# A change to a kernel

A Trainium2 kernel in raw Bass. Each change is traced through the code before it is run; then its result is given, and at the end why.

## The inputs

From the reference program:

~~~python
D_MODEL = 1024
BATCH = 1
SEQ = 256
DEPTH = 1
N_META = 16
CHUNK = 128
PAD = CHUNK - N_META
CONF_WIDTH = D_MODEL
CONF_KERNEL = 31
SSM_INNER = 2 * D_MODEL
SSM_HEAD_DIM = 64
SSM_HEADS = SSM_INNER // SSM_HEAD_DIM
SSM_GROUPS = 4
SSM_STATE = 128
SSM_CONV = 7
XBC_WIDTH = SSM_INNER + 2 * SSM_GROUPS * SSM_STATE
N_BRANCHES = 2
N_EXPERTS = 16
CAPACITY_FACTOR = 2
EXPERT_FF = 2 * D_MODEL
OFF_CONF = 0
OFF_Z = OFF_CONF + 2 * CONF_WIDTH
OFF_XBC = OFF_Z + SSM_INNER
OFF_DT = OFF_XBC + XBC_WIDTH
OFF_GATE = OFF_DT + 2 * SSM_HEADS
IN_WIDTH = OFF_GATE + N_BRANCHES * D_MODEL
EPS = 1e-6
GLA_HEADS = 4
GLA_DK = 64
GLA_DV = 128
GLA_GATE_RANK = 16
GLA_GATE_TEMP = 16.0
GLA_CHUNK = 64
SWA_HEADS = 8
SWA_KV_HEADS = 2
SWA_HEAD_DIM = 64
SWA_WINDOW = 128
SWA_BLOCK = 128
PEER_HEADS = 8
PEER_N_KEYS = 128
PEER_N_EXPERTS = PEER_N_KEYS * PEER_N_KEYS
PEER_QUERY_DIM = 256
PEER_TOPK = 16
PEER_TOKEN_BLOCK = 128
RMS_EPS = 1e-6
GLA_QK_WIDTH = GLA_HEADS * GLA_DK
def setup_inputs(seed=0):
    out = dict(first_inputs(seed))
    for name, value in second_inputs(seed + 1).items():
        if name != "x":
            out[name + "_2"] = value
    return out
def setup_inputs(seed=0):
    import zlib
    import numpy as np
    out = dict(_drawn_inputs(seed))
    spreads = {}
    factors = {'b_conf_dw': 3.736,
     'conf_ln_g': 6.147,
     'conf_ln_b': 6.094,
     'b_ssm_conv': 3.054,
     'ssm_d': 6.537,
     'w_ssm_norm': 4.605,
     'w_norm_ffn': 3.852,
     'norm1_g_2': 7.273,
     'norm2_g_2': 64.0,
     'b_gla_alpha_2': 8.0,
     'gla_norm_g_2': 24.645,
     'swa_sinks_2': 40.28,
     'swa_norm_g_2': 64.0,
     'final_g_2': 8.111}
    for name, (base, spread) in spreads.items():
        noise = np.random.default_rng([zlib.crc32(name.encode()), seed]).standard_normal(out[name].shape)
        drawn = base * np.exp(spread * noise) if base else spread * noise
        out[name] = __import__('jax').numpy.asarray(drawn.astype(out[name].dtype))
    for name, factor in factors.items():
        out[name] = (out[name] * factor).astype(out[name].dtype)
    return out
~~~

## The kernel

This version passes the check below. Parts that the changes do not touch are left out, as marked.

~~~python
from contextlib import ExitStack
import concourse.bass as bass
from concourse import mybir
P = 128
F32 = mybir.dt.float32
F32R = mybir.dt.float32r
U32 = mybir.dt.uint32
ACT = mybir.ActivationFunctionType
ALU = mybir.AluOpType
AX_X = mybir.AxisListType.X
D = 1024
KT = D // P
SEQ = 256
META = 16
T = META + SEQ
TT = ((0, 128), (128, 128), (256, T - 256))
EPS = 1e-6
CONF_TAPS = 31
CONF_PAD = CONF_TAPS // 2
SSM_TAPS = 7
SSM_PAD = SSM_TAPS // 2
INNER = 2 * D
HEADS = 32
HEAD_DIM = INNER // HEADS
GROUPS = 4
IT = INNER // P
XT = IT + 2 * GROUPS
OFF_G = D
OFF_Z = 2 * D
OFF_XBC = OFF_Z + INNER
OFF_DT = OFF_XBC + XT * P
OFF_GATE = OFF_DT + 2 * HEADS
EXPERTS = 16
CAP = 2 * T // EXPERTS
FF = 2 * D
FT = FF // P
FIRST = 1
RING = 4
SLOT = 4096
NEG = -1.0e30
SMALL = {}
# ... lines 42 to 47 left out
SMALL_COLS = sum(n for _, n in SMALL.values())
class Chain:
    def __init__(self, sem):
        self.sem, self.n = sem, 0
    def step(self, ins):
        ins.then_inc(self.sem, 1)
        self.n += 1
        return self.n
    def link(self, eng, ins):
        self.step(ins)
        eng.wait_ge(self.sem, self.n)
class Weights:
    def __init__(self, slots, arrived):
        self.slots, self.arrived = slots, arrived
        self.loads = [0] * RING
        self.units = []
        self.ready = []
        self.freed = {}
    def add(self, src, a, b):
        slot = len(self.units) % RING
        self.loads[slot] += 1
        self.ready.append((self.arrived[slot], 16 * self.loads[slot]))
        self.units.append((src, a, b))
    def add_expert(self, u, expert_in):
        self.ready.append((expert_in[u], 16))
        self.units.append((None, u, 0))
    def add_columns(self, w, c0, n, kt=KT):
        return self.add(w.rearrange("(k p) n -> p k n", p=P)[:, :, c0:c0 + n], kt, n)
    def view(self, i):
        src, a, b = self.units[i]
        return self.slots[:, i % RING, 0:a * b].rearrange("p (a b) -> p a b", a=a)
    def load(self, sp, i):
        if i >= RING:
            sp.wait_ge(*self.freed[i - RING])
        self.fetch(sp, i)
    def fetch(self, sp, i):
        if i >= len(self.units):
            return
        src, u, _ = self.units[i]
        if src is None:
            self.load_expert_unit(sp, 0, u)
        else:
            sp.dma_start(self.view(i), src).then_inc(self.ready[i][0], 16)
    def refill(self, sp, first, count):
        for i in range(first, first + count):
            self.load(sp, i + RING)
    def wait(self, pe, i):
        pe.wait_ge(*self.ready[i])
        return self.view(i)
# ... lines 97 to 101 left out
        def _(pool):
            pool.memset(s.ident[:, :], 0.0)
            pool.memset(s.ones[:, :], 1.0).then_inc(s.const_set, 1)
            pool.wait_ge(s.const_set, 1)
            pool.affine_select(out=s.ident[:, :], in_=s.ident[:, :], compare_op=ALU.not_equal, fill=1.0,
                               base=0, pattern=[[-1, P]], channel_multiplier=1)
            pool.iota(s.iota[:, :], pattern=[[1, T]], base=0, channel_multiplier=0,
                      allow_small_or_imprecise_dtypes=True)
            pool.iota(s.row[:, :], pattern=[[P, len(TT)]], base=0, channel_multiplier=1,
                      allow_small_or_imprecise_dtypes=True).then_inc(s.const_set, 1)
        @block.vector
        def _(dve):
            dve.memset(s.eps[:, :], EPS)
            dve.memset(s.cpad[:, :, :], 0.0)
            dve.memset(s.xpad[:, :, :], 0.0)
            dve.memset(s.dt_raw[:, :, :], 0.0)
        @block.sync
        def _(sp):
            sp.dma_start(s.small[:, :], s.d["small"]).then_inc(s.small_in, 16)
            sp.dma_start(s.h[:, :, :], s.d["hT"].rearrange("(k p) t -> p k t", p=P)).then_inc(s.small_in, 16)
            for i in range(RING):
                s.w.load(sp, i)
            sp.wait_ge(s.small_in, 32)
def start_load(nc, s, name, dst, src):
    loaded = s.sem(f"{name}_in")
    with nc.Block() as block:
        @block.scalar
        def _(act):
            act.dma_start(dst, src).then_inc(loaded, 16)
    return loaded
# ... lines 132 to 138 left out
        def _(act):
            for k in range(0, kt, 2):
                act.activation(squares[:, k:k + 2, :], src[:, k:k + 2, :], ACT.Square).then_inc(sq_done, 1)
            act.wait_ge(sum_done, 1)
            act.activation(s.std[:, 0:n], total, ACT.Sqrt, bias=s.eps[:, 0:1], scale=1.0 / (kt * P))\
               .then_inc(std_done, 1)
            if shift is not None:
                for k in range(kt):
                    act.wait_ge(scaled, k + 1)
                    act.activation(dst[:, k, :], dst[:, k, :], ACT.Identity, bias=shift[:, k:k + 1]).then_inc(out_done, 1)
                act.wait_ge(out_done, kt)
        @block.tensor
        def _(pe):
            for k in range(kt):
                if k % 2 == 0:
                    pe.wait_ge(sq_done, k // 2 + 1)
                last = pe.matmul(total, s.ones[:, :], squares[:, k, :], start=k == 0, stop=k == kt - 1)
            last.then_inc(sum_done, 1)
        @block.vector
        def _(dve):
            if gain is not None:
                s.dve.link(dve, dve.scalar_tensor_tensor(s.gain[:, 0:kt], gain, 1.0, weight, ALU.add, ALU.mult))
            w = weight if gain is None else s.gain
            dve.wait_ge(std_done, 1)
            s.dve.link(dve, dve.reciprocal(s.std[:, 0:n], s.std[:, 0:n]))
            for k in range(kt):
                dve.scalar_tensor_tensor(dst[:, k, :], src[:, k, :], w[:, k:k + 1], s.std[:, 0:n], ALU.mult, ALU.mult)\
                   .then_inc(scaled, 1)
            dve.wait_ge(scaled, kt)
def in_projection(nc, s):
    w = s.w
    BANKS = 4
    first = s.in_first
    UC = SLOT // KT
    TU = UC // P
# ... lines 174 to 189 left out
    SUM_AT, SQUARE_AT, VAR_AT, STD_AT, SILU_AT = ("z", KT), ("gate", 7), ("gate", 8), ("gate", 10), ("gate", 14)
    for i, (_, _, unit, _) in enumerate(tiles):
        w.freed[unit] = (tiled, i + 1)
    def convolve(dve, padded, out, m0, taps, bias, n_taps):
        for j in range(n_taps):
            for m in range(m0, m0 + 8):
                tap = taps[:, m * n_taps + j:m * n_taps + j + 1]
                src = padded[:, m, j:j + T]
                if j == 0:
                    ins = dve.tensor_scalar(out[:, m, :], src, tap, bias[:, m:m + 1], ALU.mult, ALU.add)
                else:
                    dve.wait_ge(s.dve.sem, s.dve.n - 7)
                    ins = dve.scalar_tensor_tensor(out[:, m, :], src, tap, out[:, m, :], ALU.mult, ALU.add)
                s.dve.step(ins)
        dve.wait_ge(s.dve.sem, s.dve.n)
    with nc.Block() as block:
        @block.sync
        def _(sp):
            w.refill(sp, first, u - first)
# ... lines 209 to 224 left out
                            last = pe.matmul(bank[0:n, j * 64:j * 64 + 64], s.u[:, k, t0:t0 + n], wt[:, k, :],
                                             start=k == 0, stop=k == KT - 1)
                else:
                    for k in range(KT):
                        last = pe.matmul(bank[:, 0:T], wt[:, k, c:c + P], s.u[:, k, :],
                                         start=k == 0, stop=k == KT - 1)
                last.then_inc(tiled, 1)
        @block.scalar
        def _(act):
            def x_silu():
                for g in range(XT // 8):
                    act.wait_ge(conv_done, g + 1)
                    act.activation(s.xbc[:, 8 * g:8 * g + 8, :], s.xbc[:, 8 * g:8 * g + 8, :], ACT.Silu).then_inc(xsilu, 1)
            for i, (kind, m, unit, c) in enumerate(tiles):
                if (kind, m) == SQUARE_AT:
                    act.wait_ge(centred, 1)
                    act.activation(squares, s.conf[:, :, :], ACT.Square).then_inc(squared, 1)
                elif (kind, m) == STD_AT:
                    act.wait_ge(var, 1)
                    act.activation(s.std[:, 0:T], s.ps[:, 5, 0:T], ACT.Sqrt, bias=s.eps[:, 0:1], scale=1.0 / D)\
                       .then_inc(std, 1)
                elif (kind, m) == SILU_AT:
                    for k in range(KT):
                        act.wait_ge(scaled, k + 1)
                        act.activation(s.conf[:, k, :], s.conf[:, k, :], ACT.Silu, bias=s.col("ln_b")[:, k:k + 1])\
                           .then_inc(silus, 1)
                act.wait_ge(tiled, i + 1)
                src = s.ps[:, i % BANKS, 0:T]
                if kind == "a":
                    ins = act.activation(s.cpad[:, m, CONF_PAD:CONF_PAD + T], src, ACT.Copy)
                elif kind == "g":
                    if m >= 2:
                        act.wait_ge(dve_glu, m - 1)
                    ins = act.activation(s.sig[:, m % 2, :], src, ACT.Sigmoid)
                elif kind == "x":
                    ins = act.activation(s.xpad[:, m, SSM_PAD:SSM_PAD + T], src, ACT.Copy)
                elif kind == "z":
                    ins = act.activation(s.zs[:, m, :], src, ACT.Silu)
                elif kind == "gate":
                    if m == 6:
                        x_silu()
                    ins = act.activation(s.gates[:, m, :], src, ACT.Sigmoid)
                else:
                    for j, (t0, n) in enumerate(TT):
                        ins = act.activation(s.dt_raw[0:n, j, :], s.ps[0:n, i % BANKS, j * 64:j * 64 + 64], ACT.Copy)
                ins.then_inc(evacuated, 1)
            act.wait_ge(xsilu, XT // 8)
            act.wait_ge(silus, KT)
        @block.vector
        def _(dve):
            for m in range(KT):
                dve.wait_ge(evacuated, pos["g", m] + 1)
                dve.tensor_tensor(s.cpad[:, m, CONF_PAD:CONF_PAD + T], s.cpad[:, m, CONF_PAD:CONF_PAD + T],
                                  s.sig[:, m % 2, :], ALU.mult).then_inc(dve_glu, 1)
            dve.wait_ge(dve_glu, KT)
            convolve(dve, s.cpad, s.conf, 0, s.col("conf_w"), s.col("conf_b"), CONF_TAPS)
            dve.sem_inc(conf_done, 1)
            for b in range(XT // 8):
                dve.wait_ge(evacuated, pos["x", 8 * b + 7] + 1)
                convolve(dve, s.xpad, s.xbc, 8 * b, s.col("ssm_w"), s.col("ssm_b"), SSM_TAPS)
                dve.sem_inc(conv_done, 1)
            c = s.conf
            dve.wait_ge(summed, 1)
            s.dve.link(dve, dve.tensor_scalar(s.std[:, 0:T], s.ps[:, 4, 0:T], 1.0 / D, None, ALU.mult))
            for k in range(KT):
                last = dve.tensor_tensor(c[:, k, :], c[:, k, :], s.std[:, 0:T], ALU.subtract)
            last.then_inc(centred, 1)
            dve.wait_ge(centred, 1)
            dve.wait_ge(std, 1)
            s.dve.link(dve, dve.reciprocal(s.std[:, 0:T], s.std[:, 0:T]))
            for k in range(KT):
                dve.scalar_tensor_tensor(c[:, k, :], c[:, k, :], s.col("ln_g")[:, k:k + 1], s.std[:, 0:T],
                                         ALU.mult, ALU.mult).then_inc(scaled, 1)
def softplus(nc, s, name, x, out, tmp, shape):
    free = shape[0] * shape[1]
    e, w, one, log = (tmp[:, i * free:(i + 1) * free].rearrange("p (a b) -> p a b", a=shape[0]) for i in range(4))
    neg, exp, w_out, log_out = (s.sem(f"{name}_{k}") for k in ("neg", "exp", "w", "log"))
    with nc.Block() as block:
        @block.vector
        def _(dve):
            dve.scalar_tensor_tensor(e, x, -1.0, x, ALU.mult, ALU.min).then_inc(neg, 1)
            dve.wait_ge(exp, 1)
            dve.tensor_scalar(w, e, 1.0, None, ALU.add).then_inc(w_out, 1)
            dve.wait_ge(w_out, 1)
            s.dve.link(dve, dve.tensor_scalar(one, w, 1.0, 0.0, ALU.subtract, ALU.is_equal))
            dve.wait_ge(log_out, 1)
            s.dve.link(dve, dve.tensor_tensor(log, log, one, ALU.add))
            s.dve.link(dve, dve.scalar_tensor_tensor(w, w, -1.0, one, ALU.add, ALU.add))
            s.dve.link(dve, dve.reciprocal(w, w))
            s.dve.link(dve, dve.tensor_tensor(log, log, w, ALU.mult))
            s.dve.link(dve, dve.tensor_tensor(log, log, e, ALU.mult))
            s.dve.link(dve, dve.scalar_tensor_tensor(out, x, 0.0, log, ALU.max, ALU.add))
        @block.scalar
        def _(act):
            act.wait_ge(neg, 1)
            act.activation(e, e, ACT.Exp).then_inc(exp, 1)
            act.wait_ge(w_out, 1)
            act.activation(log, w, ACT.Ln).then_inc(log_out, 1)
FWD, BWD = [], []
for _t0, _n in TT:
    FWD.append((_t0, T - _t0, sum(n for _, n, _ in FWD)))
    BWD.append((0, _t0 + _n, sum(n for _, n, _ in BWD)))
SCANS = (FWD, BWD)
SCAN_COLS = [sum(n for _, n, _ in scan) for scan in SCANS]
DECAYS = 4
def ssd_prepare(nc, s):
    dt, a = s.dt, s.a
    biased, a_ready, summed, turned, sums_out, xt, xt_out, cb, masks, aexp = (
        s.sem(f"ssd_{k}") for k in ("biased", "a", "summed", "turned", "sums_out", "xt", "xt_out", "cb", "masks", "aexp"))
    with nc.Block() as block:
        @block.vector
        def _(dve):
            for j in range(3):
                last = dve.tensor_tensor(dt[:, j, :], s.dt_raw[:, j, :], s.col("dt_bias"), ALU.add)
            s.dve.link(dve, last)
        @block.gpsimd
        def _(pool):
            pool.memset(s.upto[:, :, :], 1.0)
            pool.memset(s.since[:, :, :], 1.0).then_inc(masks, 1)
            pool.wait_ge(masks, 1)
            pool.affine_select(out=s.upto[:, :, :], in_=s.upto[:, :, :], compare_op=ALU.is_ge, fill=0.0,
                               base=0, pattern=[[-P, len(TT)], [1, T]], channel_multiplier=-1)
            pool.affine_select(out=s.since[:, :, :], in_=s.since[:, :, :], compare_op=ALU.is_ge, fill=0.0,
                               base=0, pattern=[[P, len(TT)], [-1, T]], channel_multiplier=1)\
                .then_inc(masks, 1)
        @block.scalar
        def _(act):
            act.activation(s.a_exp[:, :], s.col("a_log"), ACT.Exp)
    softplus(nc, s, "dt", dt[:, :, :], dt[:, :, :], s.xd[:, 0:4 * 192], (3, 64))
    with nc.Block() as block:
        @block.vector
        def _(dve):
            for j in range(3):
                last = dve.scalar_tensor_tensor(a[:, j, :], dt[:, j, :], -1.0, s.a_exp[:, :], ALU.mult, ALU.mult)
            last.then_inc(a_ready, 1)
            dve.wait_ge(summed, 1)
            dve.tensor_copy(s.csT[:, :], s.ps[0:64, 0, 0:T]).then_inc(sums_out, 1)
            dve.wait_ge(turned, 1)
            for j, (t0, n) in enumerate(TT):
                last = dve.tensor_scalar(s.neg_cs[0:n, j, :], s.ps[0:n, 1, 64 * j:64 * j + 64], -1.0, None, ALU.mult)
            s.dve.link(dve, last)
            for g in range(GROUPS):
                dve.wait_ge(cb, 3 * (g + 1))
                for j, (t0, n) in enumerate(TT):
                    for scan, mask, off in ((FWD, s.upto, 0), (BWD, s.since, SCAN_COLS[0])):
                        c0, width, at = scan[j]
                        last = dve.tensor_tensor(s.cb[0:n, g, off + at:off + at + width],
                                                 s.ps[0:n, 2 + (3 * g + j) % 3, c0:c0 + width],
                                                 mask[0:n, j, c0:c0 + width], ALU.mult)
                s.dve.step(last)
                last_cb = s.dve.n
                dve.wait_ge(s.dve.sem, last_cb)
                dve.sem_inc(s.cb_out, 1)
        @block.scalar
        def _(act):
            for j, (t0, n) in enumerate(TT):
                for q in range(IT // 4):
                    i = 4 * j + q
                    act.wait_ge(xt, i + 1)
                    act.activation(s.x_tok[0:n, j, 512 * q:512 * q + 512], s.ps[0:n, 5 + i % 3, :], ACT.Copy)\
                       .then_inc(xt_out, 1)
            act.wait_ge(xt_out, 12)
        @block.tensor
        def _(pe):
            pe.wait_ge(a_ready, 1)
            for d, mask in ((0, s.upto), (1, s.since)):
                for j, (t0, n) in enumerate(TT):
                    last = pe.matmul(s.ps[32 * d:32 * d + 32, 0, 0:T], a[0:n, j, 32 * d:32 * d + 32],
                                     mask[0:n, j, :], start=j == 0, stop=j == 2)
            last.then_inc(summed, 1)
            for g in range(GROUPS):
                for j, (t0, n) in enumerate(TT):
                    if g:
                        pe.wait_ge(s.cb_out, g)
                    pe.matmul(s.ps[0:n, 2 + (3 * g + j) % 3, 0:T], s.xbc[:, IT + g, t0:t0 + n],
                              s.xbc[:, IT + GROUPS + g, :], start=True, stop=True).then_inc(cb, 1)
                if g == 0:
                    pe.wait_ge(sums_out, 1)
                    for j, (t0, n) in enumerate(TT):
                        last = pe.matmul(s.ps[0:n, 1, 64 * j:64 * j + 64], s.csT[:, t0:t0 + n],
                                         s.ident[0:64, 0:64], is_transpose=True, start=True, stop=True)
                    last.then_inc(turned, 1)
            for j, (t0, n) in enumerate(TT):
                for q in range(IT // 4):
                    i = 4 * j + q
                    if i >= 3:
                        pe.wait_ge(xt_out, i - 2)
                    for r in range(4):
                        last = pe.matmul(s.ps[0:n, 5 + i % 3, P * r:P * r + P], s.xbc[:, 4 * q + r, t0:t0 + n],
                                         s.ident[:, :], is_transpose=True, start=True, stop=True)
                    last.then_inc(xt, 1)
def ssd_scan(nc, s):
    w, u_ada = s.w, s.ada_first
    c_ready, ada_done, ada_row, ada_sent, ada_t = (
        s.sem(f"ada_{k}") for k in ("c", "done", "row", "sent", "transposed"))
    ADA_PASSES = [range(22 * r + 1, 22 * r + 1 + KT) for r in range(3)]
    for n in range(12):
        w.freed[u_ada + n] = (ada_done, n // 4 + 1)
    row, held, decayed, weighted, weighted_last, scaled, head_done, y_mid, y_out = (
        s.sem(f"scan_{k}") for k in ("row", "held", "decayed", "weighted", "weighted_last", "scaled", "head_done", "y_mid",
                                     "y_out"))
    PASSES = 2 * HEADS
    AHEAD = 3
    ROWS = 4
    XD = 4
    SPANS = [((P, 0, scan[2][2]), (TT[2][1], scan[2][2], scan[2][2] + scan[2][1])) for scan in SCANS]
    def span_held(i, rows):
        return 3 * i + (2 if rows == P else 3)
    def weigh(eng, i, q):
        rows, c0, c1 = SPANS[i % 2][q]
        off = i % 2 * SCAN_COLS[0]
        return eng.tensor_tensor(s.decays[i % DECAYS][0:rows, c0:c1], s.decays[i % DECAYS][0:rows, c0:c1],
                                 s.cb[0:rows, i // 16, off + c0:off + c1], ALU.mult)
    def xd(i):
        return s.xd[:, (i % XD) * 192:(i % XD) * 192 + 192].rearrange("p (j c) -> p j c", j=3)
    def ada_products(pe, r, k):
        if k == 0:
            pe.wait_ge(c_ready, 1)
            for j in range(4):
                w.wait(pe, u_ada + 4 * r + j)
            if r == 2:
                pe.wait_ge(ada_row, 4)
        for j in range(4):
            last = pe.matmul(s.ps[32 * j:32 * j + 1, 6 + r % 2, :], s.c_act[:, k:k + 1],
                             w.view(u_ada + 4 * r + j)[:, k, :], start=k == 0, stop=k == KT - 1)
        if k == KT - 1:
            last.then_inc(ada_done, 1)
    with nc.Block() as block:
        @block.sync
        def _(sp):
            w.refill(sp, u_ada, 12)
        @block.tensor
        def _(pe):
            def decay_row(i):
                h, d = i // 2, i % 2
                if i >= ROWS:
                    pe.wait_ge(held, 3 * (i - ROWS + 1))
                pe.matmul(s.ps[:, i % ROWS, 0:T], s.ident[0:64, 32 * d + h:32 * d + h + 1].to_broadcast([64, P]),
                          s.csT[:, :], start=True, stop=True).then_inc(row, 1)
            for i in range(AHEAD):
                decay_row(i)
            for i in range(PASSES):
                h, d = i // 2, i % 2
                for r, at in enumerate(ADA_PASSES):
                    if i in at:
                        ada_products(pe, r, at.index(i))
                if i + AHEAD < PASSES:
                    decay_row(i + AHEAD)
                if h % 2 == 0 and d == 0 and h >= 4:
                    pe.wait_ge(y_out, h // 2 - 1)
                out = s.ps[64 * (h % 2):64 * (h % 2) + 64, 4 + h // 2 % 2, :]
                pe.wait_ge(scaled, i + 1)
                pe.wait_ge(weighted, i + 1)
                pe.wait_ge(weighted_last, i + 1)
                for j, (t0, n) in enumerate(TT):
                    c0, width, at = SCANS[d][j]
                    last = pe.matmul(out[:, c0:c0 + width], xd(i)[0:n, j, :], s.decays[i % DECAYS][0:n, at:at + width],
                                     start=d == 0 and j == 0, stop=d == 1 and j == 2, skip_group_check=True)
                last.then_inc(head_done, 1)
            pe.wait_ge(ada_sent, 16 * 12)
            pe.matmul(s.ps[:, 7, 0:48], s.mod48[0:48, :], s.ident[0:48, 0:48], is_transpose=True,
                      start=True, stop=True).then_inc(ada_t, 1)
        @block.scalar
        def _(act):
            def scale_x(i):
                h, d = i // 2, i % 2
                if i >= XD:
                    act.wait_ge(head_done, i - XD + 1)
                for j, (t0, n) in enumerate(TT):
                    last = act.activation(xd(i)[0:n, j, :], s.x_tok[0:n, j, 64 * h:64 * h + 64], ACT.Copy,
                                          scale=s.dt[0:n, j, 32 * d + h:32 * d + h + 1])
                last.then_inc(scaled, 1)
            act.activation(s.c_act[:, :], s.col("c"), ACT.Silu).then_inc(c_ready, 1)
            scale_x(0)
            for i in range(PASSES):
                h, d = i // 2, i % 2
                if i in (at.stop + 3 for at in ADA_PASSES):
                    r = i // 22
                    act.wait_ge(ada_done, r + 1)
                    for j in range(4):
                        act.activation(s.modrow[32 * j:32 * j + 1, r, :], s.ps[32 * j:32 * j + 1, 6 + r % 2, :],
                                       ACT.Copy).then_inc(ada_row, 1)
                    act.wait_ge(ada_row, 4 * r + 4)
                    for j in range(4):
                        n = 4 * r + j
                        act.dma_start(s.mod48[4 * n:4 * n + 4, :],
                                      s.modrow[32 * j:32 * j + 1, r, :].rearrange("o (q n) -> o q n", q=4))\
                           .then_inc(ada_sent, 16)
                for rows, c0, c1 in SPANS[d]:
                    act.wait_ge(held, span_held(i, rows))
                    act.activation(s.decays[i % DECAYS][0:rows, c0:c1], s.decays[i % DECAYS][0:rows, c0:c1],
                                   ACT.Exp).then_inc(decayed, 1)
                if i + 1 < PASSES:
                    scale_x(i + 1)
        @block.gpsimd
        def _(pool):
            for i in range(PASSES):
                pool.wait_ge(decayed, 2 * i + 1)
                weigh(pool, i, 0).then_inc(weighted, 1)
        @block.vector
        def _(dve):
            def finish(m):
                dve.wait_ge(head_done, 4 * (m + 1))
                dve.scalar_tensor_tensor(s.xbc[:, m, :], s.xbc[:, m, :], s.col("ssm_d")[:, m:m + 1],
                                         s.ps[:, 4 + m % 2, 0:T], ALU.mult, ALU.add).then_inc(y_out, 1)
                dve.wait_ge(y_out, m + 1)
                dve.tensor_tensor(s.xbc[:, m, :], s.xbc[:, m, :], s.zs[:, m, :], ALU.mult).then_inc(y_mid, 1)
            def exponents(i):
                h, d = i // 2, i % 2
                dve.wait_ge(row, i + 1)
                if i >= DECAYS:
                    dve.wait_ge(head_done, i - DECAYS + 1)
                for j, (t0, n) in enumerate(TT):
                    c0, width, at = SCANS[d][j]
                    dve.tensor_scalar(s.decays[i % DECAYS][0:n, at:at + width], s.ps[0:n, i % ROWS, c0:c0 + width],
                                      s.neg_cs[0:n, j, 32 * d + h:32 * d + h + 1], 0.0, ALU.add, ALU.min)\
                       .then_inc(held, 1)
            exponents(0)
            for i in range(PASSES):
                h, d = i // 2, i % 2
                if i + 1 < PASSES:
                    exponents(i + 1)
                dve.wait_ge(decayed, 2 * i + 2)
                weigh(dve, i, 1).then_inc(weighted_last, 1)
                if i % 4 == 1 and i > 4:
                    finish(i // 4 - 1)
            finish(HEADS // 2 - 1)
            dve.wait_ge(y_mid, HEADS // 2)
            dve.wait_ge(ada_t, 1)
            s.dve.link(dve, dve.tensor_tensor(s.mod[:, :], s.ps[:, 7, 0:48], s.col("ada_b"), ALU.add))
def project(nc, s, name, units, tiles, src, n, evacuate):
    BANKS = 8
    tiled, out = s.sem(f"{name}_tiled"), s.sem(f"{name}_out")
    kt = src.shape[1]
    for i, (unit, _, _) in enumerate(tiles):
        s.w.freed[unit] = (tiled, i + 1)
    with nc.Block() as block:
        @block.sync
        def _(sp):
            s.w.refill(sp, units[0], len(units))
        @block.tensor
        def _(pe):
            for i, (unit, c, width) in enumerate(tiles):
                wt = s.w.wait(pe, unit)
                if i >= BANKS:
                    pe.wait_ge(out, i - BANKS + 1)
                for k in range(kt):
                    last = pe.matmul(s.ps[0:width, i % BANKS, 0:n], wt[:, k, c:c + width], src[:, k, :],
                                     start=k == 0, stop=k == kt - 1)
                last.then_inc(tiled, 1)
        @block.vector
        def _(dve):
            for i, (_, _, width) in enumerate(tiles):
                dve.wait_ge(tiled, i + 1)
                evacuate(dve, i, s.ps[0:width, i % BANKS, 0:n]).then_inc(out, 1)
            dve.wait_ge(out, len(tiles))
def grid(first, tiles_per_unit, count):
    return [(first + m // tiles_per_unit, m % tiles_per_unit * P, P) for m in range(count)]
def mixer_out(nc, s):
    merged, gated = s.u, s.sem("branch_gated")
    u0 = s.conf_first
    project(nc, s, "conf_out", range(u0, u0 + 2), grid(u0, 4, KT), s.conf, T,
            lambda dve, m, prod: dve.tensor_tensor(merged[:, m, :], prod, s.gates[:, m, :], ALU.mult))
    def add_ssm(dve, m, prod):
        dve.tensor_tensor(s.gates[:, KT + m, :], prod, s.gates[:, KT + m, :], ALU.mult).then_inc(gated, 1)
        dve.wait_ge(gated, m + 1)
        return dve.tensor_tensor(merged[:, m, :], merged[:, m, :], s.gates[:, KT + m, :], ALU.add)
    project(nc, s, "ssm_out", range(u0 + 2, u0 + 6), grid(u0 + 2, 2, KT), s.xbc[:, 0:IT, :], T, add_ssm)
    project(nc, s, "mix_out", range(u0 + 6, u0 + 8), grid(u0 + 6, 4, KT), merged, T,
            lambda dve, m, prod: dve.tensor_tensor(s.h[:, m, :], s.h[:, m, :], prod, ALU.add))
SLOTS = EXPERTS * CAP
HALF = 64
PAIR = HALF + CAP
ROUNDS = -(-CAP // 8)
def route(nc, s):
    hn, aff, exp = s.u, s.aff, s.aff_exp
    names = ("logits", "copied", "shifted", "exp", "aff", "turned", "lists", "lists_t", "index_rows", "index_out",
             "onehot", "tok", "tok_out", "tok_rest", "gathered", "gathered_out")
    (logits, copied, shifted, exped, aff_ready, turned, lists, lists_t, index_rows, index_out, onehot, tok, tok_out, tok_rest,
     gathered, gathered_out) = (s.sem(f"route_{k}") for k in names)
    wr = s.w_router
    with nc.Block() as block:
        @block.sync
        def _(sp):
            for u in range(RING, EXPERT_RING):
                s.w.load_expert_unit(sp, 0, u)
        @block.tensor
        def _(pe):
            pe.wait_ge(s.router_in, 16)
            for j, (t0, n) in enumerate(TT):
                for k in range(KT):
                    last = pe.matmul(s.ps[0:n, 0, EXPERTS * j:EXPERTS * j + EXPERTS], hn[:, k, t0:t0 + n], wr[:, k, :],
                                     start=k == 0, stop=k == KT - 1)
            last.then_inc(logits, 1)
            for j, (t0, n) in enumerate(TT):
                for q in range(2):
                    i = 2 * j + q
                    if i >= 3:
                        pe.wait_ge(tok_out, i - 2)
                        pe.wait_ge(tok_rest, i - 2)
                    for r in range(4):
                        last = pe.matmul(s.ps[0:n, 5 + i % 3, P * r:P * r + P], hn[:, 4 * q + r, t0:t0 + n],
                                         s.ident[:, :], is_transpose=True, start=True, stop=True)
                    last.then_inc(tok, 1)
            pe.wait_ge(aff_ready, 1)
            for j, (t0, n) in enumerate(TT):
                last = pe.matmul(s.ps[0:EXPERTS, 1, t0:t0 + n], aff[0:n, j, :], s.ident[0:n, 0:n],
                                 is_transpose=True, start=True, stop=True)
            last.then_inc(turned, 1)
            pe.wait_ge(lists, 1)
            for q, rows in enumerate((s.index2, s.aff2)):
                last = pe.matmul(s.ps[0:PAIR, 2, EXPERTS * q:EXPERTS * q + EXPERTS], rows[:, :],
                                 s.ident[0:EXPERTS, 0:EXPERTS], is_transpose=True, start=True, stop=True)
            last.then_inc(lists_t, 1)
            for e in range(EXPERTS):
                last = pe.matmul(s.ps[:, 3 + e // 8, CAP * (e % 8):CAP * (e % 8) + CAP],
                                 s.ident[0:EXPERTS, e:e + 1].to_broadcast([EXPERTS, P]), s.index2[:, 0:CAP],
                                 start=True, stop=True)
            last.then_inc(index_rows, 1)
            pe.wait_ge(onehot, 1)
            pe.wait_ge(tok_rest, 6)
            for half in range(2):
                for m in range(KT):
                    i = KT * half + m
                    if i >= 3:
                        pe.wait_ge(gathered_out, i - 2)
                    for j, (t0, n) in enumerate(TT):
                        for part in (s.tok_hi, s.tok_lo):
                            last = pe.matmul(s.ps[:, 5 + i % 3, 0:SLOTS // 2], part[0:n, j, P * m:P * m + P],
                                             s.onehot[0:n, j, SLOTS // 2 * half:SLOTS // 2 * (half + 1)],
                                             start=j == 0 and part is s.tok_hi, stop=j == 2 and part is s.tok_lo)
                    last.then_inc(gathered, 1)
        @block.scalar
        def _(act):
            for j, (t0, n) in enumerate(TT):
                for q in range(2):
                    i = 2 * j + q
                    act.wait_ge(tok, i + 1)
                    act.activation(s.tok_hi[0:n, j, 512 * q:512 * q + 512], s.ps[0:n, 5 + i % 3, :], ACT.Copy)\
                       .then_inc(tok_out, 1)
            act.wait_ge(shifted, 1)
            act.activation(exp[:, :, :], exp[:, :, :], ACT.Exp).then_inc(exped, 1)
            for half in range(2):
                for m in range(KT):
                    i = KT * half + m
                    act.wait_ge(gathered, i + 1)
                    act.activation(s.picked[:, m, SLOTS // 2 * half:SLOTS // 2 * (half + 1)],
                                   s.ps[:, 5 + i % 3, 0:SLOTS // 2], ACT.Copy).then_inc(gathered_out, 1)
            act.wait_ge(gathered_out, 2 * KT)
        @block.vector
        def _(dve):
            link = lambda ins: s.dve.link(dve, ins)
            dve.memset(exp[:, :, :], 0.0)
            dve.memset(s.index2[:, :], -1.0)
            link(dve.memset(s.aff2[:, :], 0.0))
            dve.wait_ge(logits, 1)
            dve.tensor_copy(exp[:, 0:2, :], s.ps[:, 0, 0:2 * EXPERTS].rearrange("p (j e) -> p j e", j=2))
            link(dve.tensor_copy(exp[0:TT[2][1], 2, :], s.ps[0:TT[2][1], 0, 2 * EXPERTS:3 * EXPERTS]))
            link(dve.tensor_reduce(s.row3[:, 0:3], exp[:, :, :], AX_X, ALU.max))
            dve.tensor_tensor(exp[:, :, :], exp[:, :, :], s.row3[:, 0:3].unsqueeze(2).to_broadcast([P, 3, EXPERTS]),
                              ALU.subtract).then_inc(shifted, 1)
            for i in range(6):
                j, q, n = i // 2, i % 2, TT[i // 2][1]
                dve.wait_ge(tok_out, i + 1)
                dve.tensor_tensor(s.tok_lo[0:n, j, 512 * q:512 * q + 512], s.ps[0:n, 5 + i % 3, :],
                                  s.tok_hi[0:n, j, 512 * q:512 * q + 512].bitcast(F32), ALU.subtract).then_inc(tok_rest, 1)
            dve.wait_ge(exped, 1)
            link(dve.tensor_reduce(s.row3[:, 0:3], exp[:, :, :], AX_X, ALU.add))
            link(dve.reciprocal(s.row3[:, 0:3], s.row3[:, 0:3]))
            dve.tensor_tensor(aff[:, :, :], exp[:, :, :], s.row3[:, 0:3].unsqueeze(2).to_broadcast([P, 3, EXPERTS]),
                              ALU.mult).then_inc(aff_ready, 1)
            dve.wait_ge(turned, 1)
            link(dve.tensor_copy(s.work[:, :], s.ps[0:EXPERTS, 1, 0:T]))
# ... lines 698 to 715 left out
EXPERT_RING = 6
UNITS = 12
def expert_slot(s, u):
    q = u % EXPERT_RING
    return s.w.slots[:, (s.expert_first + q) % RING, :] if q < RING else s.extra[:, q - RING, :]
def expert_loader(s):
    def load(sp, e, u):
        if u < 8:
            src = (s.d["w_gate"], s.d["w_up"])[u // 2 % 2][e].rearrange("(k p) f -> p k f", p=P)
            c = FF // 2 * (u // 4) + 512 * (u % 2)
            src, a = src[:, :, c:c + 512], KT
        else:
            src, a = s.d["w_down"][e, 512 * (u - 8):512 * (u - 8) + 512, :].rearrange("(k p) n -> p k n", p=P), 4
        sp.dma_start(expert_slot(s, u).rearrange("p (a b) -> p a b", a=a), src).then_inc(s.expert_in[u % EXPERT_RING], 16)
    return load
# ... lines 731 to 735 left out
    def arrived(pe, e, u):
        pe.wait_ge(s.expert_in[u % EXPERT_RING], 16 * (UNITS // EXPERT_RING) * e + 16 * (u // EXPERT_RING + 1))
        return expert_slot(s, u)
    def freed(sp, e, u):
        if u < 8:
            sp.wait_ge(products, 4 * e + u // 2 + 1 + FIRST)
        else:
            sp.wait_ge(down, 4 * e + u - 8 + 1 + FIRST)
# ... lines 744 to 759 left out
        def _(pool):
            with pool.Fori(0, EXPERTS) as e:
                pool.wait_ge(products, 4 * e + FIRST)
                pool.tensor_copy(s.tokens[:, :, :], s.picked[:, :, bass.ds(e * CAP, CAP)]).then_inc(picked, 1)
# ... lines 764 to 801 left out
        def _(act):
            with act.Fori(0, EXPERTS) as e:
                for c in range(2):
                    act.wait_ge(products, 4 * e + 2 * c + 1 + FIRST)
                    act.wait_ge(hidden, 2 * e + FIRST)
                    act.activation(s.silu[:, c, :], s.ps[0:PAIR, 2 * c, :], ACT.Silu).then_inc(silu, 1)
                act.wait_ge(down, 4 * e + 4 + FIRST)
                act.wait_ge(scattered, KT * e + FIRST)
                act.activation(s.y[:, :], s.ps[0:PAIR, 5, :], ACT.Copy).then_inc(y_out, 1)
# ... lines 811 to 832 left out
GLA_HEADS, GLA_DK, GLA_DV = 4, 64, 128
GLA_BLOCK = 16
GLA_BLOCKS = SEQ // GLA_BLOCK
KEPT = [GLA_BLOCK * b * (b + 1) // 2 for b in range(GLA_BLOCKS + 1)]
LIMIT = 80.0
QT = SEQ // P
SWA_HEADS = 8
# ... lines 840 to 846 left out
        def _(sp):
            w.refill(sp, u_mix, 2)
        @block.tensor
        def _(pe):
            pe.wait_ge(s.alpha_in, 16)
            for m in range(2):
                last = pe.matmul(s.ps[:, 4 + m, 0:SEQ], s.gla_alpha[:, P * m:P * m + P], s.a_lr[:, :], start=True, stop=True)
            last.then_inc(alpha, 1)
            wm, wv = w.wait(pe, u_mix), w.wait(pe, u_v)
            for j in range(QT):
                for q, (wt, c0, n) in enumerate(((wv, 0, 512), (wm, P + 16, P))):
                    for k in range(KT):
                        last = pe.matmul(s.ps[:, 2 * j + q, 0:n], m1[:, k, P * j:P * j + P], wt[:, k, c0:c0 + n],
                                         start=k == 0, stop=k == KT - 1)
                    last.then_inc(done, 1)
        @block.scalar
        def _(act):
            for j in range(QT):
                act.wait_ge(done, 2 * j + 1)
                act.activation(s.v_gla[:, j, :], s.ps[:, 2 * j, :], ACT.Copy)
                act.wait_ge(done, 2 * j + 2)
                act.activation(s.v_swa[:, j, :], s.ps[:, 2 * j + 1, 0:P], ACT.Copy).then_inc(out, 1)
            act.activation(s.r_gla[:, :, :], s.r_gla[:, :, :], ACT.Silu)
            act.wait_ge(out, QT)
        @block.vector
        def _(dve):
            dve.memset(s.one_row[:, :], 1.0)
            dve.wait_ge(alpha, 1)
            for m in range(2):
                last = dve.tensor_scalar(s.cum[:, m, :], s.ps[:, 4 + m, 0:SEQ], s.col("gla_b")[:, m:m + 1], -1.0,
                                         ALU.add, ALU.mult)
            s.dve.link(dve, last)
# ... lines 879 to 931 left out
        def _(pool):
            pool.memset(s.causal[:, :, :], 1.0).then_inc(done, 1)
            pool.wait_ge(done, 1)
            pool.affine_select(out=s.causal[:, :, :], in_=s.causal[:, :, :], compare_op=ALU.is_ge, fill=0.0,
                               base=0, pattern=[[-P, QT], [1, SEQ]], channel_multiplier=-1).then_inc(done, 1)
# ... lines 937 to 977 left out
def window_attention(nc, s):
    PARTS = ((0, P, P), (P, 2 * P, 0))
    names = ("consts", "far", "scores", "maxed", "exp", "normed", "turned", "copied", "o", "o_out", "shift")
    consts, far, scores, maxed, exped, normed, turned, copied, o_done, o_out, shift = (s.sem(f"swa_{k}") for k in names)
    W = 3 * P
    with nc.Block() as block:
        @block.gpsimd
        def _(pool):
            pool.iota(s.dist[:, :], pattern=[[-1, 2 * P]], base=P, channel_multiplier=1,
                      allow_small_or_imprecise_dtypes=True).then_inc(consts, 1)
            pool.wait_ge(consts, 1)
            pool.affine_select(out=s.dist[:, :], in_=s.dist[:, :], compare_op=ALU.is_ge, fill=-NEG,
                               base=P, pattern=[[-1, 2 * P]], channel_multiplier=1).then_inc(consts, 1)
            pool.wait_ge(consts, 2)
            pool.affine_select(out=s.dist[:, :], in_=s.dist[:, :], compare_op=ALU.is_ge, fill=-NEG,
                               base=-1, pattern=[[1, 2 * P]], channel_multiplier=-1).then_inc(far, 1)
# ... lines 994 to 1000 left out
            def turn(h):
                pe.wait_ge(normed, h + 1)
                if h >= 2:
                    pe.wait_ge(copied, h - 1)
                for q in range(3):
                    last = pe.matmul(s.ps[:, h % 2, P * q:P * q + P], s.sc_swa[:, h, P * q:P * q + P], s.ident[:, :],
                                     is_transpose=True, start=True, stop=True)
                last.then_inc(turned, 1)
# ... lines 1009 to 1065 left out
KEYS = 128
PEER_HEADS = 8
TOPK = 16
LISTS = PEER_HEADS * TOPK
def peer_lists(nc, s):
    link_of = lambda dve: (lambda ins: s.dve.link(dve, ins))
    w, u_q = s.w, s.in2_first + 7
    BANKS, GROUP, BATCHES = 4, 4, 2
    QUERIES = 2 * PEER_HEADS
# ... lines 1075 to 1079 left out
            def score(m):
                g, half = m // GROUP, m % 2
                pe.wait_ge(query_out, m + 1)
                if g >= 2:
                    pe.wait_ge(scores_out, QT * (g - 1))
                for j in range(QT):
                    last = pe.matmul(s.ps[:, 4 + 2 * (g % 2) + j, P * (m % GROUP):P * (m % GROUP) + P],
                                     s.q_peer[:, m, P * j:P * j + P], s.peer_keys[:, half, :], start=True, stop=True)
                if m % GROUP == GROUP - 1:
                    last.then_inc(scores, 1)
# ... lines 1090 to 1111 left out
            def scores_of(g):
                act.wait_ge(scores, g + 1)
                for j in range(QT):
                    act.activation(s.peer_s[:, j, :, :].rearrange("p (a h) n -> p h a n", a=2)[:, 2 * g:2 * g + 2],
                                   s.ps[:, 4 + 2 * (g % 2) + j, :].rearrange("p (h a n) -> p h a n", h=2, a=2),
                                   ACT.Copy).then_inc(scores_out, 1)
            def exp_of(b):
                act.wait_ge(shifted, b + 1)
                act.activation(s.lists[:, b, 2, :], s.lists[:, b, 2, :], ACT.Exp).then_inc(exped, 1)
# ... lines 1121 to 1156 left out
            def best_of(g):
                dve.wait_ge(scores_out, QT * (g + 1))
                at = [(j, half, h) for j in range(QT) for half in range(2) for h in (0, 1)]
                where = [PEER_HEADS * half + 4 * j + 2 * (g % 2) + h for j, half, h in at]
                top16([s.peer_s[:, j, PEER_HEADS * half + 2 * g + h, :] for j, half, h in at],
                      [s.best[:, g // 2, i, :] for i in where], [s.place[:, g // 2, i, :] for i in where])
# ... lines 1163 to 1193 left out
TOKENS = 4
BANKS_W = 4
BODY = BANKS_W * TOKENS
# ... lines 1197 to 1203 left out
        def _(sp):
            for q in range(PEER_SLOTS):
                sp.dma_start(s.v_rows[:, q, :], s.d["peer_v"][:, q, :]).then_inc(s.v_in[q], 16)
            sp.wait_ge(m2_lo, 1)
            for q in range(PEER_SLOTS):
                sp.dma_start(s.u_rows[:, q, :], s.d["peer_u"][q]).then_inc(s.u_in[q], 16)
        @block.vector
        def _(dve):
            dve.wait_ge(m2_hi, 1)
            dve.tensor_tensor(s.m2_lo[:, :, :], s.m2, s.m2_hi[:, :, :].bitcast(F32), ALU.subtract).then_inc(m2_lo, 1)
            with dve.Fori(0, SEQ // BODY) as g:
                for b in range(BANKS_W):
                    dve.wait_ge(product, BANKS_W * g + b + 1)
                    at = bass.ds(g * BODY + b * TOKENS, TOKENS)
                    for hot, e, sem in ((s.hot1, e1, hot1), (s.hot2, e2, hot2)):
                        dve.tensor_tensor(hot[:, b, :, :], s.iota[:, 0:KEYS].unsqueeze(1).to_broadcast(shape),
                                          e[:, at].unsqueeze(2).to_broadcast(shape), ALU.is_equal).then_inc(sem, 1)
        @block.gpsimd
        def _(pool):
            with pool.Fori(0, SEQ // BODY) as g:
                for b in range(BANKS_W):
                    pool.wait_ge(hot1, BANKS_W * g + b + 1)
                    pool.tensor_tensor(s.hot1[:, b, :, :], s.hot1[:, b, :, :],
                                       gate[:, bass.ds(g * BODY + b * TOKENS, TOKENS)].unsqueeze(2).to_broadcast(shape),
                                       ALU.mult).then_inc(gated, 1)
        @block.tensor
        def _(pe):
            pe.sem_inc(product, BANKS_W)
            with pe.Fori(0, SEQ // BODY) as g:
                for b in range(BANKS_W):
                    pe.wait_ge(gated, BANKS_W * g + b + 1)
                    pe.wait_ge(hot2, BANKS_W * g + b + 1)
                    pe.wait_ge(out, BANKS_W * g + b + 1)
                    for t in range(TOKENS):
                        last = pe.matmul(s.ps[:, b, P * t:P * t + P], s.hot1[:, b, t, :], s.hot2[:, b, t, :],
                                         start=True, stop=True)
                    last.then_inc(product, 1)
        @block.scalar
        def _(act):
            act.activation(s.m2_hi[:, :, :], s.m2, ACT.Copy).then_inc(m2_hi, 1)
            act.sem_inc(out, BANKS_W)
            with act.Fori(0, SEQ // BODY) as g:
                for b in range(BANKS_W):
                    act.wait_ge(product, BANKS_W * g + b + 1 + BANKS_W)
                    act.activation(s.weight[:, bass.ds(g * BODY + b * TOKENS, TOKENS), :],
                                   s.ps[:, b, :].rearrange("p (t e) -> p t e", t=TOKENS), ACT.Copy).then_inc(out, 1)
            act.wait_ge(out, SEQ // TOKENS + BANKS_W)
PEER_SLOTS = 2
PEER_BODY = 4
def peer_experts(nc, s):
# ... lines 1254 to 1256 left out
    BODIES = KEYS // PEER_BODY
    def arrived(eng, sems, g, q):
        eng.wait_ge(sems[q % PEER_SLOTS], 16 * (PEER_BODY // PEER_SLOTS) * g + 16 * (q // PEER_SLOTS + 1))
    def u_products(pe, g, q):
        i = PEER_BODY * g + q
        pe.wait_ge(u_hi, i + 1)
        out = s.ps[:, q % 2, 0:SEQ]
        for k in range(KT):
            for m in (s.m2_hi, s.m2_lo):
                pe.matmul(out, s.u_hi[:, P * k:P * k + P], m[:, k, :], start=k == 0 and m is s.m2_hi, stop=False)
        pe.wait_ge(u_lo, i + 1)
        for k in range(KT):
            last = pe.matmul(out, s.u_lo[:, P * k:P * k + P], s.m2_hi[:, k, :], start=False, stop=k == KT - 1)
        last.then_inc(hidden, 1)
# ... lines 1271 to 1283 left out
    def upper_u(act, g, q):
        arrived(act, s.u_in, g, q)
        act.activation(s.u_hi[:, :], s.u_rows[:, q % PEER_SLOTS, :], ACT.Copy).then_inc(u_hi, 1)
    def rest_u(dve, g, q):
        dve.wait_ge(u_hi, PEER_BODY * g + q + 1)
        dve.tensor_tensor(s.u_lo[:, :], s.u_rows[:, q % PEER_SLOTS, :], s.u_hi[:, :].bitcast(F32),
                          ALU.subtract).then_inc(u_lo, 1)
    with nc.Block() as block:
        @block.sync
        def _(sp):
            def reload(g, q, ahead):
                i = PEER_BODY * g + q
                sp.wait_ge(u_lo, i + 1)
                sp.dma_start(s.u_rows[:, q % PEER_SLOTS, :], s.d["peer_u"][ahead]).then_inc(s.u_in[q % PEER_SLOTS], 16)
                sp.wait_ge(v_lo, i + 1)
                sp.dma_start(s.v_rows[:, q % PEER_SLOTS, :], s.d["peer_v"][:, ahead, :]).then_inc(s.v_in[q % PEER_SLOTS], 16)
            with sp.Fori(0, BODIES - 1) as g:
                for q in range(PEER_BODY):
                    reload(g, q, g * PEER_BODY + (q + PEER_SLOTS))
            for q in range(PEER_BODY - PEER_SLOTS):
                reload(BODIES - 1, q, KEYS - PEER_BODY + q + PEER_SLOTS)
# ... lines 1305 to 1322 left out
            def key(g, q, last=False):
                i = PEER_BODY * g + q
                act.wait_ge(hidden, i + 1)
                act.activation(s.gelu2[:, :], s.ps[:, q % 2, 0:SEQ], ACT.Gelu).then_inc(gelu, 1)
                if not last:
                    upper_u(act, g, q + 1)
                act.wait_ge(weighted, i + 1)
                act.activation(s.act_hi[:, q % 2, :], s.act2[:, q % 2, :], ACT.Copy).then_inc(act_hi, 1)
                arrived(act, s.v_in, g, q)
                act.wait_ge(used, i + FIRST)
                act.activation(s.v_hi[:, :], s.v_rows[:, q % PEER_SLOTS, :], ACT.Copy).then_inc(v_hi, 1)
# ... lines 1334 to 1371 left out
        def _(pe):
            for k in range(KT):
                for j in range(QT):
                    last = pe.matmul(s.ps[:, k, P * j:P * j + P], s.y2[:, j, P * k:P * k + P], s.ident[:, :],
                                     is_transpose=True, start=True, stop=True)
                last.then_inc(turned, 1)
        @block.vector
        def _(dve):
            for k in range(KT):
                dve.wait_ge(turned, k + 1)
                dve.scalar_tensor_tensor(s.x[:, k, :], s.ps[:, k, 0:SEQ], s.mod[:, 5 * KT + k:5 * KT + k + 1],
                                         s.x[:, k, :], ALU.mult, ALU.add).then_inc(added, 1)
            dve.wait_ge(added, KT)
# ... lines 1385 to 1399 left out
        def evacuate(dve, i, prod):
            if i < 2 or 8 <= i < 12:
                out = s.qk_gla[:, i, :] if i < 2 else s.q_swa[:, i - 8, :]
                return dve.tensor_scalar(out, prod, 0.125, None, ALU.mult)
            out = s.qk_gla[:, i, :] if i < 4 else s.r_gla[:, i - 4, :] if i < 8 else s.k_swa[:, :] if i == 12 else s.a_lr[:, :]
            return dve.tensor_copy(out, prod)
# ... lines 1406 to 1464 left out
def build_program(nc, d, out, stop=None):
    s = Core()
    s.nc, s.d, s.out = nc, d, out
    with ExitStack() as whole:
        def opener(stack):
            return lambda name, shape, dt=F32: stack.enter_context(nc.sbuf_tensor(name, shape, dt))
        stage_sems = []
        s.sem = lambda name: whole.enter_context(nc.semaphore(name))
        s.ps = whole.enter_context(nc.psum_tensor("ps", [P, 8, 512], F32))
# ... lines 1474 to 1486 left out
        def stage_sem(name):
            stage_sems.append(nc.alloc_semaphore(name))
            return stage_sems[-1]
# ... lines 1490 to 1565 left out
def clear_banks(nc, s):
    with nc.Block() as block:
        @block.vector
        def _(dve):
            dve.memset(s.ps[0:P, 0:6, :], 0.0)
# ... lines 1571 to 1600 left out
def finish(nc, s):
    done = s.sem("out_done")
    with nc.Block() as block:
        @block.sync
        def _(sp):
            sp.dma_start(s.out.rearrange("(k p) t -> p k t", p=P), s.x[:, :, :]).then_inc(done, 16)
            sp.wait_ge(done, 16)
def declare(nc, arrays):
    d = {k: nc.dram_tensor(f"in_{k}", a.shape, mybir.dt.from_np(a.dtype), kind="ExternalInput").ap()
         for k, a in arrays.items()}
    return d, nc.dram_tensor("out_T", (D, SEQ), F32, kind="ExternalOutput").ap()
def layout(x):
    import numpy as np
    def cols(a):
        return np.asarray(a).reshape(-1, P).T
    def taps(a, kt):
        a = np.asarray(a)[0]
        return a.reshape(a.shape[0], kt, P).transpose(2, 1, 0).reshape(P, -1)
    def everywhere(a):
        a = np.asarray(a).reshape(1, -1)
        return np.broadcast_to(a, (P, a.shape[1]))
# ... lines 1622 to 1652 left out
def kernel(**inputs):
    import concourse.bacc as _bacc
    from concourse.bass_utils import run_bass_kernel_spmd as _run
    nc = _bacc.Bacc("TRN2", target_bir_lowering=False, num_devices=1)
    arrays = layout(inputs)
    build_program(nc, *declare(nc, arrays))
    r = _run(nc, [{f"in_{k}": a for k, a in arrays.items()}], core_ids=[0])
    return r.results[0]["out_T"].T.reshape(1, SEQ, D)
~~~

## The check

Each version is built for the chip and then run in the instruction-level simulator with its race detector on. The run must end, and the outputs must be finite and agree with the reference within bounds. A version can fail by a data race, a semaphore race, a deadlock, NaN or inf, wrong values, a read of memory that it has not written, or a refusal by the build. The simulator fills memory that was never written with NaN and refuses most reads of bytes that still belong to an earlier tile. The race detector takes semaphore waits and drains, with what follows from them, as order. Queue order serves between TensorE's matmuls and transposes, except in the row-tile case below; on another engine it does not order a compute instruction's write after an earlier compute instruction's read, whatever the distance. It also counts as data races, when nothing orders them, two engines on one PSUM bank and 32-partition quadrant, reads included; two matmuls from different row tiles of one tiling mode into one bank and quadrant; and two Pool instructions in which different Q7 cores both read or both write the same 16 partitions, the cores being counted from each operand's start partition. A wait on an engine's compute instruction covers its earlier compute instructions. Most reads of SBUF or PSUM bytes last written under another tensor's name are refused, padding included.

## Change 1, to the kernel above

~~~diff
--- before.py
+++ after.py
@@ -417,7 +417,7 @@
     w, u_ada = s.w, s.ada_first
     c_ready, ada_done, ada_row, ada_sent, ada_t = (
         s.sem(f"ada_{k}") for k in ("c", "done", "row", "sent", "transposed"))
-    ADA_PASSES = [range(22 * r + 1, 22 * r + 1 + KT) for r in range(3)]
+    ADA_PASSES = [range(18 * r + 1, 18 * r + 1 + 2 * KT, 2) for r in range(3)]
     for n in range(12):
         w.freed[u_ada + n] = (ada_done, n // 4 + 1)
     row, held, decayed, weighted, weighted_last, scaled, head_done, y_mid, y_out = (
@@ -499,7 +499,7 @@
             for i in range(PASSES):
                 h, d = i // 2, i % 2
                 if i in (at.stop + 3 for at in ADA_PASSES):
-                    r = i // 22
+                    r = i // 20
                     act.wait_ge(ada_done, r + 1)
                     for j in range(4):
                         act.activation(s.modrow[32 * j:32 * j + 1, r, :], s.ps[32 * j:32 * j + 1, 6 + r % 2, :],
~~~

### Trace

1. Hunks, in order.
 - Hunk 1, `ADA_PASSES`: the three ranges of eight passes get step 2 and a spacing of 18. It touches when `ada_products` writes banks 6 and 7 and when `ada_done` rises.
 - Hunk 2, scalar block: `r = i // 22` becomes `r = i // 20`. It touches the `ada_done` wait value, the `s.modrow` column, bank `6 + r % 2`, the `ada_row` wait and the `s.mod48` rows.

2. The ranges by hand, with KT = 8.
 - Before: 1..8, 23..30 and 45..52, with stops 9, 31 and 53.
 - After, r = 0: `range(1, 17, 2)` = 1, 3, ..., 15, stop 17.
 - After, r = 1: `range(19, 35, 2)` = 19, 21, ..., 33, stop 35.
 - After, r = 2: `range(37, 53, 2)` = 37, ..., 51, stop 53.
 Each has eight members, so `at.index(i)` gives k = 0..7 in order. All lie below PASSES = 64, and no pass belongs to two ranges. The products are complete in count.

3. Does interleaving break the PSUM accumulation? For r = 0, `s.ps[32 * j:32 * j + 1, 6 + r % 2, :]` is bank 6, held open from pass 1 to pass 15. In between, PE writes `decay_row` in banks `i % ROWS` = 0..3 and the y outputs in banks `4 + h // 2 % 2` = 4 and 5. Neither is bank 6 or 7. By the Trainium skill's PSUM page, a start flag clears bits over its own bank and quadrants only, so the open group keeps its bits. The four j groups sit in four quadrants. This closes.

4. Weight units: at k = 0, `w.wait(pe, u_ada + 4 * r + j)` needs the units of group r. The sync block's `w.refill(sp, u_ada, 12)` waits on `(ada_done, n // 4 + 1)`. Units for r = 1 start loading once `ada_done` is 1, which PE gives at pass 15. PE then asks for them at pass 19. No cycle there: the load depends only on an earlier PE pass.

5. The evacuation on ACT: `if i in (at.stop + 3 for at in ADA_PASSES)`. The trigger passes are 17 + 3 = 20, 35 + 3 = 38 and 53 + 3 = 56. Before the change they were 12, 34 and 56, and `i // 22` gave 0, 1, 2. Now `i // 20` gives:
 - i = 20: r = 1.
 - i = 38: r = 1.
 - i = 56: r = 2.
 The value r = 0 never occurs. Index 20 falls exactly on the divisor.

6. Does the wrong r only mislabel a row, or does it block? At i = 20, ACT executes `act.wait_ge(ada_done, r + 1)`, that is `ada_done >= 2`. The only increment is `if k == KT - 1: last.then_inc(ada_done, 1)`. The first comes at PE pass 15, the second at PE pass 33. So ACT at its pass 20 waits for PE to reach pass 33.

7. Can PE reach pass 33 while ACT stands at pass 20?
 - ACT's program order in pass i is: the ada block, then the Exp activations with `.then_inc(decayed, 1)`, then `scale_x(i + 1)`. While stopped at i = 20, ACT has issued exponents for passes 0..19, so `decayed` ends at 40. `scaled` reaches 21, since `scale_x(20)` ran at the end of pass 19.
 - Pool at i = 20 runs `pool.wait_ge(decayed, 2 * i + 1)`, needing 41. It has 40, so `weighted` stops at 20.
 - DVE at i = 20 runs `dve.wait_ge(decayed, 2 * i + 2)`, needing 42. It stops, with `weighted_last` at 20.
 - PE at i = 20 passes `pe.wait_ge(scaled, 21)` and stops at `pe.wait_ge(weighted, 21)`.
 PE has by then done only k = 0 of r = 1, at pass 19; k = 7 at pass 33 is out of reach. `ada_done` stays at 1.

8. Is there another source for `ada_done`? It is created in `ssd_scan` by `s.sem(f"ada_{k}")` and printed increments are only in `ada_products`. The sync block only waits on it. The whole of `ssd_scan` is printed, so no hidden line there breaks the cycle. ACT waits for PE, PE for Pool, Pool for ACT.

9. Later places, briefly. Were the wait met, `act.wait_ge(ada_row, 4 * r + 4)` at i = 20 would need 8 with only 4 given, a second block. The r = 0 column of `s.modrow` and rows 0..15 of `s.mod48` would also stay unwritten. These lie behind the first stop.

10. Could a race come before the stop? Up to pass 19, bank 6 and 7 accesses are all PE writes; ACT reads none before pass 20. The other waits are unaltered. Nothing new precedes the stop.

11. Weighing: the cycle at ACT pass 20 holds on every schedule, because it rests on semaphore counts alone. The forecast is that the run stops in the scan, with ACT, Pool, DVE and PE waiting on each other at pass 20.

Verdict before the run: it deadlocks (chance of passing: 2 in 100).

### Result

The version deadlocked.

~~~text
DeadlockException: Deadlock detected!
simulate(): machine quiescent with 22 timeline(s) still parked — deadlock:
  core 0 I-2260: parked on SemWait { wait: SyncWait { sync_type: semaphore, id: 151, ant_name: Some("ada_done"), wait_mode: sem_ge_imm, wait_value: Some(2), wait_reg: None }, receive_overhead_ns: 0 }
  core 0 I-2493: parked on SemWait { wait: SyncWait { sync_type: semaphore, id: 158, ant_name: Some("scan_weighted"), wait_mode: sem_ge_imm, wait_value: Some(21), wait_reg: None }, receive_overhead_ns: 12 }
  core 0 I-3077: parked on SemWait { wait: SyncWait { sync_type: semaphore, id: 151, ant_name: Some("ada_done"), wait_mode: sem_ge_imm, wait_value: Some(2), wait_reg: None }, receive_overhead_ns: 8 }
  core 0 I-3497: parked on SemWait { wait: SyncWait { sync_type: semaphore, id: 157, ant_name: Some("scan_decayed"), wait_mode: sem_ge_imm, wait_value: Some(41), wait_reg: None }, receive_overhead_ns: 35 }
[cut]
~~~

## Trying a fix

Steps 5 to 7 found it: `r = i // 20` gives 1 at pass 20, hence `ada_done` at 2, `scan_weighted` at 21 and `scan_decayed` at 41; the message is cut after four waits. The repair must map passes 20, 38 and 56 to 0, 1 and 2.

~~~diff
--- before.py
+++ after.py
@@ -500,5 +500,5 @@
                 h, d = i // 2, i % 2
                 if i in (at.stop + 3 for at in ADA_PASSES):
-                    r = i // 20
+                    r = (i - 20) // 18
                     act.wait_ge(ada_done, r + 1)
                     for j in range(4):
~~~

With the new spacing, `(i - 20) // 18` gives 0, 1 and 2. The `ada_done` waits then need counts that PE gives at passes 15, 33 and 51. `ada_row` reaches 4 at ACT pass 20, before PE needs it at pass 37 to reuse bank 6, and ends at 12. `ada_sent` reaches 192, so the last transpose can run. The remaining risk is a group check on accumulations held open longer, but the old order interleaved them with the same matmuls. Chance of passing: 95 in 100.

The patched version passed the check.

The patched version passed, which bears out the forecast counts in the simulator; it was not run on a chip. The patch cures the fault: each evacuation now waits for its own group's `ada_done`. It adds no wait and gives up nothing of the change, since the step of 2 and the spacing of 18 stay. No other printed line recovers the number of an `ada` group from the pass by division; the `i // 16` in `weigh` selects an SSM group and does not depend on `ADA_PASSES`. Hunk 1 was run only with a changed divisor line. By the arithmetic the old `i // 22` also gives 0, 1 and 2 at passes 20, 38 and 56, so it is the divisor of hunk 2 that brings the fault; that combination was not run.

## Why change 1 failed

The deciding rule is the code's semaphore arithmetic: a wait can end only if the increments it counts do not depend on work that the waiter issues later. Before the change the triggers 12, 34 and 56, divided by 22, gave 0, 1 and 2, so each wait asked for a group that PE had already closed. A chip would hang too: the Trainium skill's page on debugging hangs names unsatisfiable semaphore waits as a cause.

The trace in hindsight. The forecast of the trace was right. Step 5 decided it by computing r as 1 at pass 20, and steps 6 and 7, which hold on a recount, closed the cycle. Step 7 does not show that PE passes `y_out` at pass 20; the code does, since four `finish` calls (passes 5, 9, 13, 17) meet the wait for 4. Step 9's second block, `ada_row` 8 against 4, lies behind the first and was not reached; the patched version lacks it, its r being 0, 1, 2. No step rested on left-out lines.

To carry over. When a schedule of passes is shifted and a stage index is recovered by integer division of the pass number, evaluate the division at every trigger pass, then check that the semaphore count it selects can be reached before the waiter's own later work is needed.
